# A change to a kernel

A Trainium2 kernel in raw Bass. Each change is traced through the code before it is run; then its result is given, and at the end why.

## The inputs

From the reference program:

~~~python
D_MODEL = 1024
BATCH = 1
SEQ = 1024
DEPTH = 2
GRID_W = 64
CTX_LEN = 256
EPS = 1e-6
NEG_INF = -1e30
HEAD_DIM = 64
N_Q_HEADS = (D_MODEL // 2) // HEAD_DIM
N_KV_HEADS = N_Q_HEADS // 4
Q_GROUP = N_Q_HEADS // N_KV_HEADS
WINDOW = 128
BLOCK = 128
ROPE_BASE = 10000.0
ATT_WIDTH = N_Q_HEADS * HEAD_DIM
KV_WIDTH = N_KV_HEADS * HEAD_DIM
GM_WIDTH = D_MODEL // 2
GM_GROUPS = 8
GM_GROUP_DIM = GM_WIDTH // GM_GROUPS
CHUNK = 128
Q_END = ATT_WIDTH
KV_END = Q_END + 2 * KV_WIDTH
IN_WIDTH = KV_END + 2 * GM_WIDTH
MIX_WIDTH = ATT_WIDTH + GM_WIDTH
POOL_SIZES = (2, 4, 8, 16)
POOL_GROUPS = len(POOL_SIZES)
POOL_GROUP_DIM = D_MODEL // POOL_GROUPS
D_FF_DENSE = 256 * ((8 * D_MODEL // 3 + 255) // 256)
N_EXPERTS = 8
TOP_K = 2
D_FF_EXPERT = 7 * D_MODEL // 2
N_EVEN = (DEPTH + 1) // 2
N_ODD = DEPTH // 2
kernel_name = "hybrid_window_gmlp_pool_moe_dit"
_drawn_inputs = setup_inputs
def setup_inputs(seed: int = 0) -> dict:
    key = jax.random.key(seed)
    ks = jax.random.split(key, 24)
    D = D_MODEL
    f32 = jnp.float32
    nrm = lambda k, shp, s: jax.random.normal(k, shp, f32) * s
    return {
        "x": nrm(ks[0], (BATCH, SEQ, D), 1.0),
        "c": nrm(ks[1], (BATCH, D), 1.0),
        "ctx": nrm(ks[2], (BATCH, CTX_LEN, D), 1.0),
        "c_ctx": nrm(ks[3], (D,), 1.0),
        "w_ada": nrm(ks[4], (DEPTH, D, 6 * D), D ** -0.5),
        "b_ada": nrm(ks[5], (DEPTH, 6 * D), 0.02),
        "w_in": nrm(ks[6], (N_EVEN, D, IN_WIDTH), D ** -0.5),
        "attn_sink": nrm(ks[7], (N_EVEN, N_Q_HEADS), 1.0),
        "gm_gain": 1.0 + nrm(ks[8], (N_EVEN, GM_WIDTH), 0.1),
        "gm_w_s": nrm(ks[9], (N_EVEN, GM_GROUPS, CHUNK, CHUNK), CHUNK ** -0.5),
        "gm_b_s": 1.0 + nrm(ks[10], (N_EVEN, GM_GROUPS, CHUNK), 0.1),
        "w_out": nrm(ks[11], (N_EVEN, MIX_WIDTH, D), MIX_WIDTH ** -0.5),
        "ffn_w_gate": nrm(ks[12], (N_EVEN, D, D_FF_DENSE), D ** -0.5),
        "ffn_w_up": nrm(ks[13], (N_EVEN, D, D_FF_DENSE), D ** -0.5),
        "ffn_w_down": nrm(ks[14], (N_EVEN, D_FF_DENSE, D), D_FF_DENSE ** -0.5),
        "pool_w": nrm(ks[15], (N_ODD, POOL_GROUPS, POOL_GROUP_DIM, POOL_GROUP_DIM), POOL_GROUP_DIM ** -0.5),
        "pool_scale": 1.0 + nrm(ks[16], (N_ODD, D), 0.1),
        "router_w": nrm(ks[17], (N_ODD, D, N_EXPERTS), D ** -0.5),
        "moe_w_gate": nrm(ks[18], (N_ODD, N_EXPERTS, D, D_FF_EXPERT), D ** -0.5),
        "moe_w_up": nrm(ks[19], (N_ODD, N_EXPERTS, D, D_FF_EXPERT), D ** -0.5),
        "moe_w_down": nrm(ks[20], (N_ODD, N_EXPERTS, D_FF_EXPERT, D), D_FF_EXPERT ** -0.5),
        "final_gain": 1.0 + nrm(ks[21], (D,), 0.1),
    }
def setup_inputs(seed=0):
    import zlib
    import numpy as np
    out = dict(_drawn_inputs(seed))
    spreads = {}
    factors = {'attn_sink': 31.127}
    for name, (base, spread) in spreads.items():
        noise = np.random.default_rng([zlib.crc32(name.encode()), seed]).standard_normal(out[name].shape)
        drawn = base * np.exp(spread * noise) if base else spread * noise
        out[name] = __import__('jax').numpy.asarray(drawn.astype(out[name].dtype))
    for name, factor in factors.items():
        out[name] = (out[name] * factor).astype(out[name].dtype)
    return out
~~~

## The kernel

This version passes the check below. Parts that the changes do not touch are left out, as marked.

~~~python
from contextlib import ExitStack
import numpy as np
import concourse.bass as bass
from concourse import mybir
P = 128
D = 1024
SEQ = 1024
CTX_LEN = 256
DEPTH = 2
GRID_W = 64
EPS = 1e-6
NEG_INF = -1e30
HEAD = 64
# ... lines 14 to 30 left out
TX = SEQ // P
TC = CTX_LEN // P
# ... lines 33 to 35 left out
TILES_PASS = TOKENS // P
EARLY_TILES = 3
# ... lines 38 to 43 left out
def constants():
    f = np.float32
    out = {"ident": np.eye(P, dtype=f), "ones": np.ones((P, P), f)}
    axis = HEAD // 2
# ... lines 48 to 78 left out
    def sem(name):
        used.append(nc.alloc_semaphore(f"{phase}_{name}"))
        return used[-1]
    ctx.callback(clear)
    return sem
def modulation_phase(nc, mod, dram, keep, first_load):
# ... lines 85 to 87 left out
    with ctx:
        def sb(n, s, d=F):
            return ctx.enter_context(nc.sbuf_tensor(f"mod_{n}", s, d))
# ... lines 91 to 95 left out
        sem = phase_semaphores(nc, ctx, "mod")
# ... lines 97 to 104 left out
        square = sb("square", [P, D])
# ... lines 106 to 113 left out
        small_ld, x_ld = sem("small_ld"), [sem(f"x_ld{i}") for i in range(3)]
# ... lines 115 to 117 left out
        squared, rooted, inverted, normed, eps_ok = (sem(n) for n in ("squared", "rooted", "inverted", "normed", "eps_ok"))
        turned, whole, rounded, split = sem("turned"), sem("whole"), sem("rounded"), sem("split")
        CHUNKS = 2 * D // 512
        GROUPS = [(0, 4, 0), (4, 4, 0), (TX, TC, 2)]
        block = ctx.enter_context(nc.Block())
        @block.sync
        def _(sp):
            sp.dma_start(c_col[:, 0, :], mod["c"].rearrange("a (k p) -> p (a k)", p=P)).then_inc(small_ld, 16)
            sp.dma_start(c_col[:, 1, :], mod["c_ctx"].rearrange("(k p) -> p k", p=P)).then_inc(small_ld, 16)
            sp.dma_start(keep["ident"][:, :], dram["ident"]).then_inc(small_ld, 16)
            x_tiles = mod["x"].rearrange("a (t p) d -> p (a t) d", p=P)
            def load_w(n):
                s = slice(n * 512, (n + 1) * 512)
                sp.dma_start(w_sb[n % WBUF][:, :, :], mod["w_ada"][0, :, s].rearrange("(k p) f -> p k f", p=P))\
                  .then_inc(w_ld[n % WBUF], 16)
                sp.dma_start(b_sb[n % WBUF][:, :], mod["b_ada"][0, s].partition_broadcast(P)).then_inc(w_ld[n % WBUF], 16)
            for n in range(WBUF):
                load_w(n)
            sp.dma_start(x_sb[:, 0:4, :], x_tiles[:, 0:4, :]).then_inc(x_ld[0], 16)
            sp.wait_ge(wide_out, 1)
            load_w(WBUF)
            sp.dma_start(x_sb[:, 4:TX, :], x_tiles[:, 4:TX, :]).then_inc(x_ld[1], 16)
            sp.dma_start(x_sb[:, TX:TX + TC, :], mod["ctx"].rearrange("a (t p) d -> p (a t) d", p=P)).then_inc(x_ld[2], 16)
            first_load(sp)
# ... lines 142 to 181 left out
        def _(act):
            act.wait_ge(small_ld, 48)
            act.activation(c_silu[:, :, :], c_col[:, :, :], ACT.Silu).then_inc(silu, 1)
            act.wait_ge(eps_ok, 1)
            for g, (first, tiles, _) in enumerate(GROUPS):
                act.wait_ge(x_ld[g], 16)
                for t in range(first, first + tiles):
                    if t:
                        act.wait_ge(squared, t)
                    act.activation(square[:, :], x_sb[:, t, :], ACT.Square, accum_out=sums[:, t:t + 1]).then_inc(squared, 1)
                act.wait_ge(squared, first + tiles)
                act.activation(root[:, first:first + tiles], sums[:, first:first + tiles], ACT.Sqrt, scale=1.0 / D,
                               bias=eps[:, 0:1]).then_inc(rooted, 1)
            act.wait_ge(col_out, CHUNKS)
            i = 0
            for first, tiles, col in GROUPS:
                w = tiles * P
                for k in range(KD):
                    act.wait_ge(turned, i + 1)
                    if i >= 2:
                        act.wait_ge(split, i - 1)
                    act.activation(x_full[:, i % 2, 0:w], turn_ps[i % 3][:, 0:w], ACT.Identity,
                                   scale=keep["attn_cols"][:, col, k:k + 1], bias=keep["attn_cols"][:, col + 1, k:k + 1])\
                       .then_inc(whole, 1)
                    act.wait_ge(whole, i + 1)
                    act.activation(keep["x_hi"][:, k, first * P:first * P + w], x_full[:, i % 2, 0:w], ACT.Copy)\
                       .then_inc(rounded, 1)
                    i += 1
        @block.vector
        def _(dve):
# ... lines 212 to 231 left out
            def normalize(g):
                first, tiles, _ = GROUPS[g]
# ... lines 234 to 254 left out
def projection_phase(nc, w_in, w_ada, dram, keep):
# ... lines 256 to 258 left out
    with ctx:
        def sb(n, s, d=F):
            return ctx.enter_context(nc.sbuf_tensor(f"proj_{n}", s, d))
# ... lines 262 to 266 left out
        sem = phase_semaphores(nc, ctx, "proj")
        W = 256
# ... lines 269 to 278 left out
        square = sb("square", [P, W])
# ... lines 280 to 286 left out
        summed, pick_ok, vec_mm, vec_out = (sem(n) for n in ("summed", "pick_ok", "vec_mm", "vec_out"))
        tab_ld, raw_ld = sem("tab_ld"), [sem(f"raw_ld{i}") for i in range(2)]
        rounded, split, mm, turned, turned_out, ready, chain, squared = (
# ... lines 290 to 302 left out
        block = ctx.enter_context(nc.Block())
        @block.sync
        def _(sp):
            rows = w_in.rearrange("a (k p) f -> p (a k) f", p=P)
            for i, piece in enumerate(PIECES):
                if i >= 2:
                    sp.wait_ge(mm, last_unit[i - 2] + 1)
                to, done = raw[i % 2], raw_ld[i % 2]
                at = {"q0": 0, "q1": W, "kv": Q_END, "u0": KV_END, "u1": KV_END + W, "v0": KV_END + 2 * W,
                      "v1": KV_END + 3 * W}[piece]
                if i > 0:
                    sp.dma_start(to[:, :, :], rows[:, :, at:at + W]).then_inc(done, 16)
                if i == 0:
                    sp.dma_start(cos[:, :, :], dram["cos"].rearrange("(t p) f -> p t f", p=P)).then_inc(tab_ld, 16)
                    sp.dma_start(sin[:, :, :], dram["sin"].rearrange("(t p) f -> p t f", p=P)).then_inc(tab_ld, 16)
# ... lines 318 to 406 left out
        def _(dve):
            chain_n = [0]
            def link(ins):
                chain_n[0] += 1
                ins.then_inc(chain, 1)
                dve.wait_ge(chain, chain_n[0])
# ... lines 413 to 447 left out
            for u, (i, t) in enumerate(UNITS):
# ... lines 449 to 463 left out
                if PIECES[i] != "kv":
                    rotate(u, t, 4)
                    whole = with_cos[:, :].rearrange("p (h f) -> p h f", h=4)
# ... lines 467 to 475 left out
                whole = with_cos[:, 0:P].rearrange("p (h f) -> p h f", h=2)
# ... lines 477 to 484 left out
        def _(pool):
            pool.memset(keep["pick"][:, :], 0.0).then_inc(pick_ok, 1)
            pool.wait_ge(pick_ok, 1)
            pool.memset(keep["pick"][:, VEC_ROWS - 1:VEC_ROWS], 1.0).then_inc(pick_ok, 1)
            for j in range(MOD_LOADS):
                layer, vec = REST_VECTORS[j // 2]
                if j >= 2:
                    pool.wait_ge(summed, (j - 1) * KD // 2)
                rows = slice(j % 2 * D // 2, (j % 2 + 1) * D // 2)
                pool.dma_start(w_mod[j % 2][:, :, :], w_ada[layer, rows, vec * D:(vec + 1) * D].rearrange("(k p) f -> p k f", p=P))\
                    .then_inc(w_mod_ld[j % 2], 16)
            pool.wait_ge(vec_out, 1)
            pool.wait_ge(turned_out, len(turns))
def attention_phase(nc, sink, w_ada, dram, keep):
# ... lines 499 to 501 left out
    with ctx:
        def sb(n, s, d=F):
            return ctx.enter_context(nc.sbuf_tensor(f"att_{n}", s, d))
        def ps(n, s):
            return ctx.enter_context(nc.psum_tensor(f"att_{n}_ps", s, F))
        sem = phase_semaphores(nc, ctx, "att")
# ... lines 508 to 513 left out
        w_mod_ld, summed = [sem(f"w_mod_ld{i}") for i in range(2)], sem("summed")
# ... lines 515 to 526 left out
        ld, made, scored, chain, minus_ok, exp_ok = (sem(n) for n in ("ld", "made", "scored", "chain", "minus", "exp"))
        turned, copied, valued, scaled, inverse_ok, written = (
# ... lines 529 to 534 left out
        block = ctx.enter_context(nc.Block())
        @block.sync
        def _(sp):
            sp.dma_start(prob[0][:, 0:3 * P], dram["mask"]).then_inc(ld, 16)
            sp.dma_start(sinks[:, :], sink[0, :].partition_broadcast(P)).then_inc(ld, 16)
            def load_mod(j):
                layer, vec = VECTORS[j // 2]
                if j >= 2:
                    sp.wait_ge(summed, (j - 1) * KD // 2)
                rows = slice(j % 2 * D // 2, (j % 2 + 1) * D // 2)
                sp.dma_start(w_mod[j % 2][:, :, :], w_ada[layer, rows, vec * D:(vec + 1) * D].rearrange("(k p) f -> p k f", p=P))\
                  .then_inc(w_mod_ld[j % 2], 16)
            for j in range(2 * len(VECTORS)):
                load_mod(j)
        @block.tensor
        def _(pe):
# ... lines 551 to 578 left out
            def value(g, quarter):
# ... lines 580 to 587 left out
                tiles = [(j, TX + j) for j in range(TC)] + [(TC + j, first // P + j) for j in range((last - first) // P)]
# ... lines 589 to 605 left out
        def _(dve):
            chain_n = [0]
            def link(ins):
                chain_n[0] += 1
                ins.then_inc(chain, 1)
                dve.wait_ge(chain, chain_n[0])
# ... lines 612 to 656 left out
        def _(act):
            act.wait_ge(ld, 32)
            act.activation(ident_r[:, :], keep["ident"][:, :], ACT.Copy).then_inc(made, 1)
            act.activation(mask_r[:, :], prob[0][:, 0:3 * P], ACT.Copy).then_inc(made, 1)
            def exps(s):
                n, h = STEPS[s]
                first, last, _ = band(n)
                b, less, keys = s % 3, minus[n % 2][:, h:h + 1], last - first + CTX
                act.wait_ge(minus_ok, s + 1)
                if s >= PROBS:
                    act.wait_ge(turned, s - PROBS + 1)
                act.activation(sink_exp[b][:, :], sinks[:, h:h + 1], ACT.Exp, bias=less)
                act.activation(prob[s % PROBS][:, 0:keys], score_ps[s % 2][:, FAR:FAR + keys], ACT.Exp, bias=less,
                               accum_out=sums[b][:, :]).then_inc(exp_ok, 1)
            def copy_turned(s):
                n, h = STEPS[s]
                first, last, _ = band(n)
                g, h, keys = s // GROUP, s % GROUP, last - first + CTX
                act.wait_ge(turned, s + 1)
                if g >= 2:
                    act.wait_ge(valued, g - 1)
                act.activation(prob_t[g % 2][:, 0:keys // P, h, :],
                               turn_ps[:, FAR:FAR + keys].rearrange("p (a q) -> p a q", q=P), ACT.Copy).then_inc(copied, 1)
            S = len(STEPS)
            for s in range(S + 3):
                if s >= 3:
                    copy_turned(s - 3)
                if s < S:
                    exps(s)
        @block.gpsimd
        def _(pool):
            for s, (n, h) in enumerate(STEPS):
                first, last, _ = band(n)
                row = prob[s % PROBS][:, 0:last - first + CTX]
                pool.wait_ge(inverse_ok, s + 1)
                pool.tensor_scalar(row, row, inverse[s % 3][:, 0:1], None, ALU.mult).then_inc(scaled, 1)
def mixer_output_phase(nc, b_ada, gm, ffn_w, dram, keep):
# ... lines 694 to 696 left out
    with ctx:
        def sb(n, s, d=F):
            return ctx.enter_context(nc.sbuf_tensor(f"mix_{n}", s, d))
# ... lines 700 to 704 left out
        sem = phase_semaphores(nc, ctx, "mix")
        GM = D // 2
# ... lines 707 to 717 left out
        gain = sb("gain", [P, GM])
# ... lines 719 to 733 left out
        w_s_ld, gain_ld, vec_ld, bias_ld, x_ld = sem("w_s_ld"), sem("gain_ld"), sem("vec_ld"), sem("bias_ld"), [sem(f"x_ld{i}") for i in range(2)]
# ... lines 735 to 737 left out
        w_turned, w_copied, summed, rooted, rstd_ok, v_ok, mixed, gm_ok = (
            sem(n) for n in ("w_turned", "w_copied", "summed", "rooted", "rstd_ok", "v_ok", "mixed", "gm_ok"))
        turned, cat_rounded, cat_split, y_mm, y_read, x_ok, squared, s_root, s_rstd, x_normed = (
# ... lines 741 to 750 left out
        block = ctx.enter_context(nc.Block())
        x_tiles = gm["x"].rearrange("a (t p) d -> (a t) p d", p=P)
        @block.sync
        def _(sp):
# ... lines 755 to 757 left out
            for b in range(BLOCKS):
                k = slice(b * KB, (b + 1) * KB)
                sp.dma_start(w_raw[:, k, :], blocks[:, k, :]).then_inc(w_ld[b], 16)
                if b == 0:
                    at = 0
                    for layer, vectors in ((0, range(2, 6)), (1, range(6))):
                        rows = b_ada[layer, vectors[0] * D:(vectors[-1] + 1) * D].rearrange("(r d) -> r d", d=512)
# ... lines 765 to 790 left out
        def _(pool):
            pool.memset(first[:, :, :], 0.0).then_inc(made, 1)
            pool.wait_ge(made, 1)
            pool.memset(first[0:1, 0, :], 1.0)
            pool.memset(first[0:2, 1, :], 1.0).then_inc(made, 1)
            pool.wait_ge(made, 2)
            pool.memset(first[0:1, 1, :], 0.0).then_inc(made, 1)
# ... lines 798 to 992 left out
def pool_phase(nc, pool_scale, ident, dram, keep):
# ... lines 994 to 996 left out
    with ctx:
        def sb(n, s, d=F):
            return ctx.enter_context(nc.sbuf_tensor(f"pool_{n}", s, d))
# ... lines 1000 to 1004 left out
        sem = phase_semaphores(nc, ctx, "pool")
# ... lines 1006 to 1017 left out
        square = [sb(f"square{i}", [P, D])[:, :] for i in range(2)]
# ... lines 1019 to 1027 left out
        mod_ld, out_ld, added = (sem(n) for n in ("mod_ld", "out_ld", "added"))
        x_st = keep["pool_stored"]
        x_ld = [sem(f"x_ld{t}") for t in range(TX)]
        squared, rooted, ready = ([sem(f"{n}{i}") for i in range(2)] for n in ("squared", "rooted", "ready"))
        h_rounded, h_split, tables_ok, band_ok = sem("h_rounded"), sem("h_split"), sem("tables_ok"), sem("band_ok")
        chain, eps_ok, scaled_ok, h_ok, diffed, copied, y_mm, y_read, x_ok, normed = (
            sem(n) for n in ("chain", "eps_ok", "scaled_ok", "h_ok", "diffed", "copied", "y_mm", "y_read", "x_ok", "normed"))
        block = ctx.enter_context(nc.Block())
        @block.sync
        def _(sp):
            for t in (*range(READY, TX), *range(READY)):
                sp.dma_start(x[:, t, :], dram["x2"][t * P:(t + 1) * P, :]).then_inc(x_ld[t], 16)
                if t == READY:
                    for i, to in enumerate((shift, scale)):
                        sp.dma_start(to[:, :], dram["pool_mod"][i, :].partition_broadcast(P)).then_inc(mod_ld, 16)
            sp.dma_start(gate[:, :], dram["pool_mod"][2, :].partition_broadcast(P)).then_inc(out_ld, 16)
            sp.dma_start(scales[:, :], pool_scale[0, :].partition_broadcast(P)).then_inc(out_ld, 16)
            for t in range(TX):
                sp.wait_ge(normed, t + 1)
                sp.dma_start(dram["x3"][t * P:(t + 1) * P, :], x[:, t, :]).then_inc(x_st, 16)
                sp.dma_start(dram["xn"][t * P:(t + 1) * P, :], x_norm[:, t, :]).then_inc(x_st, 16)
# ... lines 1049 to 1099 left out
        def _(act):
            def sum_squares(which, t):
                i = which * TX + t
                n = t if which else t - READY
                if n:
                    act.wait_ge(squared[which], n)
                act.activation(square[which], x[:, t, :], ACT.Square, accum_out=sums[:, i:i + 1]).then_inc(squared[which], 1)
                act.wait_ge(squared[which], n + 1)
                act.activation(root[:, i:i + 1], sums[:, i:i + 1], ACT.Sqrt, scale=1.0 / D, bias=eps[:, 0:1]).then_inc(rooted[which], 1)
# ... lines 1109 to 1129 left out
            def norm(t):
                act.wait_ge(x_ok, t + 1)
                sum_squares(1, t)
                act.wait_ge(ready[1], t + 1)
# ... lines 1134 to 1140 left out
            act.wait_ge(eps_ok, 1)
# ... lines 1142 to 1156 left out
        def _(dve):
            chain_n = [0]
            def link(ins):
                chain_n[0] += 1
                ins.then_inc(chain, 1)
                dve.wait_ge(chain, chain_n[0])
            def norm(which, t):
                i = which * TX + t
                n = t if which else t - READY
                dve.wait_ge(rooted[which], n + 1)
                dve.reciprocal(rstd[:, i:i + 1], root[:, i:i + 1]).then_inc(ready[which], 1)
                dve.wait_ge(ready[which], n + 1)
# ... lines 1169 to 1176 left out
            def add_dense(t):
                dve.wait_ge(x_ld[t], 16)
# ... lines 1179 to 1182 left out
            dve.memset(eps[:, :], EPS).then_inc(eps_ok, 1)
# ... lines 1184 to 1195 left out
            for t in range(TX):
# ... lines 1197 to 1202 left out
                if t == 0:
                    dve.wait_ge(out_ld, 32)
                if t < READY:
                    dve.wait_ge(x_ld[t], 16)
# ... lines 1207 to 1219 left out
def routing_phase(nc, router_w, dram, keep):
    F, I = mybir.dt.float32, mybir.dt.int32
    ACT, ALU, AX = mybir.ActivationFunctionType, mybir.AluOpType, mybir.AxisListType
    ctx = ExitStack()
    with ctx:
        def sb(n, s, d=F):
            return ctx.enter_context(nc.sbuf_tensor(f"route_{n}", s, d))
# ... lines 1227 to 1231 left out
        sem = phase_semaphores(nc, ctx, "route")
        E = N_EXPERTS
        router = sb("router", [P, KD, E])
        before = sb("before", [P, P])
# ... lines 1236 to 1246 left out
        either = sb("either", [P, TX, E])
# ... lines 1248 to 1259 left out
        M = MAX_PASSES_PAD
        started, ended, here, part, counts = (sb(n, [P, M, E]) for n in ("started", "ended", "here", "part", "counts"))
# ... lines 1262 to 1279 left out
        ld, turned, h_ok, logit_mm, chain, exp_ok, either_ok, ranked, placed, listed = (
            sem(n) for n in ("ld", "turned", "h_ok", "logit_mm", "chain", "exp_ok", "either_ok", "ranked",
                             "placed", "listed"))
        gap_ok, logit_t_mm, logit_t_out, router_ld = (sem(n) for n in ("gap_ok", "logit_t_mm", "logit_t_out", "router_ld"))
        block = ctx.enter_context(nc.Block())
        @block.sync
        def _(sp):
            sp.dma_start(router[:, :, :], router_w.rearrange("a (k p) e -> p (a k) e", p=P)).then_inc(router_ld, 16)
            for to, name in ((before[:, :], "before"), (ones[:, :], "ones"), (keep["tokens"][:, :], "tokens")):
                sp.dma_start(to, dram[name]).then_inc(ld, 16)
            sp.dma_start(expert_of[:, :], dram["count_up"][0:E].partition_broadcast(P)).then_inc(ld, 16)
            sp.dma_start(pass_of[:, :], dram["count_up"][0:M].partition_broadcast(P)).then_inc(ld, 16)
            sp.dma_start(width_of[:, :], dram["width_starts"].partition_broadcast(P)).then_inc(ld, 16)
            sp.dma_start(half_of[:, :], dram["half_starts"].partition_broadcast(P)).then_inc(ld, 16)
            sp.dma_start(spare_starts[:, :], dram["spare_starts"].partition_broadcast(P)).then_inc(ld, 16)
            sp.dma_start(lanes[:, :], dram["lanes"].partition_broadcast(P)).then_inc(ld, 16)
            sp.dma_start(tile_starts[:, :], dram["tile_starts"].partition_broadcast(P)).then_inc(ld, 16)
            sp.wait_ge(keep["pool_stored"], 32 * TX)
        @block.tensor
        def _(pe):
# ... lines 1300 to 1323 left out
            pe.wait_ge(ld, 16 * 10)
# ... lines 1325 to 1334 left out
        def _(act):
            for i in range(2 * KD):
                k = i % KD
                act.wait_ge(turned, i + 1)
                act.activation(h[i][:, :], turn_ps[i % 3][:, :], ACT.Identity, scale=keep["moe_cols"][:, 0, k:k + 1],
                               bias=keep["moe_cols"][:, 1, k:k + 1]).then_inc(h_ok, 1)
            act.wait_ge(gap_ok, 1)
            act.activation(gap_exp[:, :], gap[:, :], ACT.Exp).then_inc(exp_ok, 1)
        @block.vector
        def _(dve):
            chain_n = [0]
            def link(ins):
                chain_n[0] += 1
                ins.then_inc(chain, 1)
                dve.wait_ge(chain, chain_n[0])
# ... lines 1350 to 1355 left out
            dve.wait_ge(ld, 16 * 10)
# ... lines 1357 to 1389 left out
            link(dve.tensor_scalar(small["gap2"][:, :], small["half"][:, :], float(-ROUND), float(TOKENS), ALU.mult, ALU.add))
            link(dve.tensor_tensor(small["gap2"][:, :], small["gap2"][:, :], small["over"][:, :], ALU.mult))
            link(dve.tensor_scalar(small["room"][:, :], small["gap2"][:, :], -1.0, float(TOKENS), ALU.mult, ALU.add))
# ... lines 1393 to 1397 left out
            link(dve.tensor_tensor(picked[:, :, :], picked[:, :, :], over_tiles(small["gap2"][:, :]), ALU.mult))
            link(dve.tensor_tensor(ranks[:, :, :], ranks[:, :, :], picked[:, :, :], ALU.add))
            link(dve.scalar_tensor_tensor(slots[:, :, :], over_tiles(starts[:, :]), float(TOKENS), ranks[:, :, :],
                                          ALU.mult, ALU.add))
            for i in range(TOP_K):
                link(dve.tensor_tensor(picked[:, :, :], slots[:, :, :], chosen[i][:, :, :], ALU.mult))
# ... lines 1404 to 1410 left out
            link(dve.scalar_tensor_tensor(lane_no[:, :], tile_no[:, :], float(-P), slot_row, ALU.mult, ALU.add))
            dve.tensor_tensor(in_tile[:, :, 1, :], hot[:, :, :],
                              keep["weight"][:, :, :].rearrange("p i t -> p (i t)").unsqueeze(2).to_broadcast([P, M2, L]), ALU.mult)
# ... lines 1414 to 1418 left out
            dve.tensor_tensor(in_tile[:, :, 0, :], in_tile[:, :, 0, :], hot[:, :, :], ALU.mult)
# ... lines 1420 to 1426 left out
            link(dve.tensor_tensor(part[:, :, :], by_expert(starts[:, :]), by_pass, ALU.subtract))
            dve.tensor_tensor(here[:, :, :], started[:, :, :], ended[:, :, :], ALU.mult)
            link(dve.tensor_tensor(counts[:, :, :], part[:, :, :], by_expert(small["room"][:, :]), ALU.mult))
            link(dve.tensor_tensor(counts[:, :, :], counts[:, :, :], by_expert(chose), ALU.add))
            link(dve.tensor_tensor(counts[:, :, :], counts[:, :, :], by_expert(small["room"][:, :]), ALU.min))
            link(dve.tensor_tensor(counts[:, :, :], counts[:, :, :], here[:, :, :], ALU.mult))
            dve.reduce_sum(count[:, :], counts[:, :, :], AX.X)
            link(dve.tensor_tensor(part[:, :, :], here[:, :, :], by_expert(expert_of[:, :]), ALU.mult))
            dve.reduce_sum(table_f[:, 0, :], part[:, :, :], AX.X)
            link(dve.tensor_tensor(above[:, :, :], count[:, :].unsqueeze(2).to_broadcast([P, M, len(WIDTHS)]),
                                   width_of[:, :].unsqueeze(1).to_broadcast([P, M, len(WIDTHS)]), ALU.is_gt))
            link(dve.reduce_sum(table_f[:, 1, :], above[:, :, :], AX.X))
            link(dve.tensor_copy(table_f[:, 0, M - 1:M], ends[:, E - 1:E]))
            dve.tensor_copy(keep["table"][:, :, :], table_f[0:1, :, :])
            dve.wait_ge(listed, 1)
# ... lines 1442 to 1448 stand in the diff
    with ctx:
# ... lines 1450 to 1500 stand in the diff
                act.wait_ge(squared, t + 1)
# ... lines 1502 to 1514 stand in the diff
    passes, C = shape
    gate_w, up_w, down_w = weights
    ctx = ExitStack()
    with ctx:
        def sb(n, s, d=F):
            return ctx.enter_context(nc.sbuf_tensor(f"{name}_{n}", s, d))
        def ps(n):
            return ctx.enter_context(nc.psum_tensor(f"{name}_{n}", [P, TOKENS], F))
        def in_place(n, s):
            raw = nc.alloc_sbuf_tensor_at(f"{name}_raw_{n}", s, F, offset=nc.sbuf_base)
            return sb(n, s, R), raw
        sem = phase_semaphores(nc, ctx, name)
# ... lines 1527 to 1552 left out
        x_loaded, all_stored = (sem(n) for n in ("x_ld", "all_st"))
# ... lines 1554 to 1572 left out
        def wait_stored(eng, p, t):
            if table is not None or p:
                eng.wait_ge(y_stored[t], p * 16 + S0)
# ... lines 1576 to 1580 left out
        block = ctx.enter_context(nc.Block())
# ... lines 1582 to 1651 left out
        def _(sp):
# ... lines 1653 to 1667 left out
            def expert_of(p):
                if table is None:
                    return 0
                return sp.value_load(table[0:1, 0, bass.ds(p, 1)], min_val=0, max_val=gate_w.shape[0] - 1)
# ... lines 1672 to 1688 left out
        def _(pool):
# ... lines 1690 to 1699 left out
            def load_pooled():
                pool.memset(pooled["early_eps"][:, :], EPS).then_inc(pool_ready, 1)
                for t in range(TILES_PASS):
                    pool.wait_ge(y_stored[t], 16)
                    if t >= 2:
                        pool.dma_start(y_out[:, t, :], pool_mod[t - 2, :].partition_broadcast(P)).then_inc(pool_mod_ld, 16)
# ... lines 1706 to 1708 left out
            def scatter_result(p):
                pool.wait_ge(u_done, (p + 1) * C * FB + 1 + U0)
                for t in range(TILES_PASS):
# ... lines 1712 to 1715 left out
                    pool.sem_inc(scattered, 1)
                    results.add(pool, t, y_out[:, t, :]).then_inc(y_stored[t], 16)
            def name_rows(p):
                for t in range(TILES_PASS):
                    pool.wait_ge(y_stored[t], p * 16 + S0)
                results.name_rows(pool, p).then_inc(weighed, 1)
                pool.wait_ge(weighed, p + 1)
            def last_pass(p):
                name_rows(p)
# ... lines 1725 to 1731 stand in the diff
            def one_pass(p):
                if table is not None:
                    name_rows(p)
                if has_next(p):
                    fetch(p + 1)
                if aside and p == 0:
                    for to, rows in aside:
                        pool.dma_start(to, rows).then_inc(aside_ld, 16)
                if table is not None:
                    scatter_result(p)
# ... lines 1742 to 1745 left out
            if table is not None:
# ... lines 1747 to 1749 left out
                for t, rows in enumerate(results.spare_rows):
                    pool.dma_start(rows, y_out[0:1, t, :]).then_inc(y_stored[t], 16)
            if table is None:
                for stored in early["x_st"]:
                    pool.wait_ge(stored, X_STORED)
                each_pass(pool, one_pass)
            else:
                with pool.Fori(0, passes - 1) as p:
                    follows = pool.value_load(table[0:1, 1, bass.ds(p + 1, 1)], min_val=0, max_val=len(WIDTHS))
# ... lines 1759 to 1765 left out
        def _(pe):
# ... lines 1767 to 1788 left out
            def hidden(p, c, par, width, narrow):
# ... lines 1790 to 1792 left out
                for f in range(FB):
                    for bank, w_hi, w_lo, split, freed, done in (
# ... lines 1795 to 1802 left out
                        last.then_inc(done, 1)
# ... lines 1804 to 1820 left out
            def turn_result(p, width, narrow):
                tiles = -(-width // P)
                if narrow:
                    pe.wait_ge(y_whole, p + 1)
                for t in range(tiles):
# ... lines 1826 to 1828 left out
                    for half in range(2):
# ... lines 1830 to 1836 left out
                        last.then_inc(y_turned, KD - (2 * tiles - 1) if final else 1)
# ... lines 1838 to 1916 left out
        def _(act):
            act.sem_inc(silu_done, H0)
            act.sem_inc(y_left, O0)
            def round_up(n, par, raw, hi, loaded, rounded, freed, count):
                act.wait_ge(freed, count)
                act.wait_ge(loaded[par], (n - par) * 8 + 16)
# ... lines 1923 to 1966 left out
            def pass_of_few(p, load_width):
                act.wait_ge(y_turned, p * KD + T0)
                act.dma_start(gate_all, gate_row.partition_broadcast(P)).then_inc(gate_loaded, 16)
# ... lines 1970 to 1984 left out
            def one_pass(p, width, narrow, load_width):
# ... lines 1986 to 2028 left out
                tiles = -(-width // P)
                for t in range(TILES_PASS):
                    if t < tiles:
# ... lines 2032 to 2035 left out
                        act.activation(y_out[:, t, 0:D // 2], y_ps[2 * t % 4][:, :], ACT.Copy, scale=weight_at(t))\
                           .then_inc(y_left, TILES_PASS - tiles + 1 if t == tiles - 1 else 1)
# ... lines 2038 to 2051 left out
        def _(dve):
# ... lines 2053 to 2084 left out
            def whole(p, c, f, width, narrow):
# ... lines 2086 to 2099 left out
            def add(p, c, db, cols, first=False):
# ... lines 2101 to 2106 left out
                else:
                    dve.wait_ge(y_added, (n - 1) * KD + db + 1 + A0)
                    dve.scalar_tensor_tensor(y_t[:, db, 0:cols], y_ps[db % 4][:, 0:cols], gate,
                                             y_t[:, db, 0:cols], ALU.mult, ALU.add).then_inc(y_added, 1)
# ... lines 2111 to 2114 left out
            def whole_few(p, c, par):
# ... lines 2116 to 2118 left out
                dve.tensor_tensor(gated, gated, g_ps[par][:, CHUNK_FF:2 * CHUNK_FF], ALU.mult).then_inc(h_whole, FB)
# ... lines 2120 to 2149 left out
            def one_pass(p, width, narrow, load_width):
# ... lines 2151 to 2155 left out
                def step(c, par, share=2, rest_next=True):
# ... lines 2157 to 2173 left out
                    if share == 1:
                        dve.wait_ge(y_turned, p * KD + T0)
                        if early is not None and p == 0:
                            for stored in early["x_st"]:
                                dve.wait_ge(stored, X_STORED)
# ... lines 2179 to 2225 left out
                tiles = -(-width // P)
                for t in range(tiles):
# ... lines 2228 to 2231 left out
                    dve.tensor_scalar(y_out[:, t, D // 2:D], y_ps[(2 * t + 1) % 4][:, :], weight_at(t), None, ALU.mult)\
                       .then_inc(y_right, TILES_PASS - tiles + 1 if t == tiles - 1 else 1)
# ... lines 2234 to 2245 left out
def backbone(nc, a, tables, out):
    F, R, I = mybir.dt.float32, mybir.dt.float32r, mybir.dt.int32
    dram = dict(tables)
    for name, shape, dtype in (("pool_mod", [4, D], F), ("x2", [SEQ, D], F), ("x3", [SEQ + TOKENS, D], F),
                               ("xn", [SEQ + TOKENS, D], F)):
        dram[name] = nc.dram_tensor(f"scratch_{name}", shape, dtype).ap()
    outer = ExitStack()
    with outer:
        outer.enter_context(nc.allow_non_contiguous_dma(reason="small vectors and tables, one number to a partition"))
        def sb(stack, n, s, d=F):
            return stack.enter_context(nc.sbuf_tensor(n, s, d))
        keep = {
            "ident": sb(outer, "ident", [P, P]),
            "ffn_cols": sb(outer, "ffn_cols", [P, 3, KD]),
            "moe_cols": sb(outer, "moe_cols", [P, 3, KD]),
            "weight": sb(outer, "weight", [P, TOP_K, TX]),
            "token_of": sb(outer, "token_of", [P, LISTED_TILES], I),
            "weight_of": sb(outer, "weight_of", [P, LISTED_TILES]),
            "row_now": sb(outer, "row_now", [P, TILES_PASS], I),
# ... lines 2265 to 2269 left out
        picked = outer.enter_context(nc.semaphore("picked"))
        gathered = outer.enter_context(nc.semaphore("gathered"))
        named = outer.enter_context(nc.semaphore("named"))
        keep["x_st"] = [outer.enter_context(nc.semaphore(f"x_st{i}")) for i in range(2)]
        keep["ffn_first_ld"] = outer.enter_context(nc.semaphore("ffn_first_ld"))
        right, right_short, left, tokens_side = ExitStack(), ExitStack(), ExitStack(), ExitStack()
        with left:
            keep["attn_cols"] = left.enter_context(nc.sbuf_tensor("attn_cols", [P, 4, KD], F))
            keep["c_silu"] = left.enter_context(nc.sbuf_tensor("c_silu", [P, 2, KD], F))
            with right:
                with tokens_side:
# ... lines 2281 to 2284 left out
                    keep["first_ld"] = outer.enter_context(nc.semaphore("first_ld"))
# ... lines 2286 to 2314 left out
        def tile_rows(y):
            return lambda p, t: y[bass.ds((p * TILES_PASS + t) * P, P), :]
# ... lines 2317 to 2320 left out
        with pooling:
            keep["dense_rows"] = sb(pooling, "dense_rows", [P, TILES_PASS, D])
            keep["pool_stored"] = pooling.enter_context(nc.semaphore("pool_stored"))
# ... lines 2324 to 2329 left out
            for name, shape in (("pool_band", [P, groups, 3, P]),
                                ("pool_weights", [P, groups, wide // P, wide])):
                keep[name] = sb(pooling, name, shape)
# ... lines 2333 to 2346 left out
        def slot_tile(pool, p, t, to):
            if t == 0:
                pool.tensor_copy(keep["token_now"][:, :], keep["token_of"][:, bass.ds(p * TILES_PASS, TILES_PASS)]).then_inc(picked, 1)
                pool.wait_ge(picked, p + 1)
            pool.sem_inc(gathered, 1)
            rows = bass.IndirectOffsetOnAxis(ap=keep["token_now"][:, t:t + 1], axis=0)
            if type(p) is int:
                return pool.indirect_dma_start(to, None, dram["xn"], rows)
            return pool.indirect_dma_start(to, None, dram["xn"][0:SEQ, :], rows, bounds_check=SEQ - 1, oob_is_err=False)
        class results:
            weight_now = keep["weight_now"]
            spare_rows = [dram["x3"][SEQ + t:SEQ + t + 1, :] for t in range(TILES_PASS)]
            @staticmethod
            def name_rows(pool, p):
                here = bass.ds(p * TILES_PASS, TILES_PASS)
                pool.tensor_copy(keep["row_now"][:, :], keep["token_of"][:, here]).then_inc(named, 1)
                pool.wait_ge(named, p + 1)
                return pool.tensor_copy(keep["weight_now"][:, :], keep["weight_of"][:, here])
            @staticmethod
            def take(pool, t, to):
                pool.sem_inc(gathered, 1)
# ... lines 2368 to 2376 stand in the diff
                                               rows, None, bounds_check=SEQ - 1, oob_is_err=False, compute_op=mybir.AluOpType.add)
# ... lines 2378 to 2387 stand in the diff
def kernel(**inputs):
    import concourse.bacc as bacc
    from concourse.bass_utils import run_bass_kernel_spmd
    nc = bacc.Bacc("TRN2", target_bir_lowering=False, num_devices=1, dynamic_dma_scratch_size=8192)
    arrays, aps, tables = {}, {}, {}
    def declare(name, a):
        arrays[name] = a
        return nc.dram_tensor(name, a.shape, mybir.dt.from_np(a.dtype), kind="ExternalInput").ap()
    for name in _INS:
        aps[name] = declare(f"in_{name}", np.ascontiguousarray(inputs[name]))
# ... lines 2398 to 2402 left out
    return r.results[0]["out"]
~~~

## The check

Each version is built for the chip and then run in the instruction-level simulator with its race detector on. The run must end, and the outputs must be finite and agree with the reference within bounds. A version can fail by a data race, a semaphore race, a deadlock, NaN or inf, wrong values, a read of memory that it has not written, or a refusal by the build. The simulator fills memory that was never written with NaN and refuses most reads of bytes that still belong to an earlier tile. The race detector takes semaphore waits and drains, with what follows from them, as order. Queue order serves between TensorE's matmuls and transposes, except in the row-tile case below; on another engine it does not order a compute instruction's write after an earlier compute instruction's read, whatever the distance. It also counts as data races, when nothing orders them, two engines on one PSUM bank and 32-partition quadrant, reads included; two matmuls from different row tiles of one tiling mode into one bank and quadrant; and two Pool instructions in which different Q7 cores both read or both write the same 16 partitions, the cores being counted from each operand's start partition. A wait on an engine's compute instruction covers its earlier compute instructions. Most reads of SBUF or PSUM bytes last written under another tensor's name are refused, padding included.

## Change 1, to the kernel above

~~~diff
--- before.py
+++ after.py
@@ -1442,7 +1442,7 @@
             dve.scalar_tensor_tensor(keep["token_of"][:, :], list_ps[:, 0:LISTED_TILES], token_f[:, 0:1], spare_starts[:, :],
                                      ALU.add, ALU.add)
             dve.tensor_copy(keep["weight_of"][:, :], list_ps[:, LISTED_TILES:2 * LISTED_TILES])
-def output_phase(nc, final_gain, dram, keep, out):
+def output_phase(nc, keep, out):
     F, I = mybir.dt.float32, mybir.dt.int32
     ACT, ALU = mybir.ActivationFunctionType, mybir.AluOpType
     ctx = ExitStack()
@@ -1450,51 +1450,30 @@
         def sb(n, s, d=F):
             return ctx.enter_context(nc.sbuf_tensor(f"out_{n}", s, d))
         sem = phase_semaphores(nc, ctx, "out")
-        EARLY = keep["out_early"].shape[1]
-        N = TX + TILES_PASS
-        gain = sb("gain", [P, D])
-        late = sb("late", [P, TX - EARLY, D])
+        N = TILES_PASS
+        gain = keep["out_gain"]
         square = [sb(f"square{i}", [P, D]) for i in range(2)]
         sums, root, rstd = (sb(n, [P, N]) for n in ("sums", "root", "rstd"))
         eps, warm = sb("eps", [P, 1]), sb("warm", [P, 1])
-        ld, eps_ok, squared, rooted, ready, done = (sem(n) for n in ("ld", "eps_ok", "squared", "rooted", "ready", "done"))
-        x_ld = keep["early_ld"] + [sem(f"x_ld{t}") for t in range(EARLY, TX)]
-        stored, summed, written = sem("stored"), sem("summed"), sem("written")
-        x = ([keep["out_early"][:, t, :] for t in range(EARLY)] + [late[:, t, :] for t in range(TX - EARLY)]
-             + [keep["moe_y"][:, t, :] for t in range(TILES_PASS)])
+        eps_ok, squared, rooted, ready, done, summed, written = (
+            sem(n) for n in ("eps_ok", "squared", "rooted", "ready", "done", "summed", "written"))
+        x = [keep["moe_y"][:, t, :] for t in range(N)]
         block = ctx.enter_context(nc.Block())
-        def wait_row(eng, t):
-            if t < TX:
-                eng.wait_ge(x_ld[t], 16)
-            else:
-                eng.wait_ge(summed, t - TX + 1)
-        @block.sync
-        def _(sp):
-            sp.dma_start(gain[:, :], final_gain.partition_broadcast(P)).then_inc(ld, 16)
-            for t in range(EARLY, TX):
-                sp.dma_start(x[t], dram["x3"][t * P:(t + 1) * P, :]).then_inc(x_ld[t], 16)
-            rows = out.rearrange("a (t p) d -> (a t) p d", p=P)
-            for t in range(TX):
-                sp.wait_ge(done, t + 1)
-                sp.dma_start(rows[t], x[t]).then_inc(stored, 16)
-            sp.wait_ge(stored, 16 * TX)
         @block.gpsimd
         def _(pool):
-            for t in range(TILES_PASS):
-                pool.tensor_tensor(x[TX + t], x[TX + t], keep["moe_rows"][:, t, :], ALU.add).then_inc(summed, 1)
-            pool.wait_ge(stored, 16 * TX)
+            pool.wait_ge(keep["out_st"], 16 * TX)
             whole = out.rearrange("a s d -> (a s) d")
-            for t in range(TILES_PASS):
-                pool.wait_ge(done, TX + t + 1)
-                pool.indirect_dma_start(whole, bass.IndirectOffsetOnAxis(ap=keep["row_now"][:, t:t + 1], axis=0), x[TX + t], None,
+            for t in range(N):
+                pool.wait_ge(done, t + 1)
+                pool.indirect_dma_start(whole, bass.IndirectOffsetOnAxis(ap=keep["row_now"][:, t:t + 1], axis=0), x[t], None,
                                         bounds_check=SEQ - 1, oob_is_err=False).then_inc(written, 16)
-            pool.wait_ge(written, 16 * TILES_PASS)
+            pool.wait_ge(written, 16 * N)
         @block.scalar
         def _(act):
             act.wait_ge(eps_ok, 1)
             act.activation(warm[:, :], eps[:, :], ACT.Sqrt)
             for t in range(N):
-                wait_row(act, t)
+                act.wait_ge(summed, t + 1)
                 if t >= 2:
                     act.wait_ge(squared, t - 1)
                 act.activation(square[t % 2][:, :], x[t], ACT.Square, accum_out=sums[:, t:t + 1]).then_inc(squared, 1)
@@ -1502,13 +1481,19 @@
                 act.activation(root[:, t:t + 1], sums[:, t:t + 1], ACT.Sqrt, scale=1.0 / D, bias=eps[:, 0:1]).then_inc(rooted, 1)
         @block.vector
         def _(dve):
+            def add_rows(t):
+                dve.tensor_tensor(x[t], x[t], keep["moe_rows"][:, t, :], ALU.add).then_inc(summed, 1)
             dve.memset(eps[:, :], EPS).then_inc(eps_ok, 1)
-            dve.wait_ge(ld, 16)
+            dve.wait_ge(keep["gain_ld"], 16)
+            add_rows(0)
+            add_rows(1)
             for t in range(N):
                 dve.wait_ge(rooted, t + 1)
                 dve.reciprocal(rstd[:, t:t + 1], root[:, t:t + 1]).then_inc(ready, 1)
                 dve.wait_ge(ready, t + 1)
                 dve.scalar_tensor_tensor(x[t], x[t], rstd[:, t:t + 1], gain[:, :], ALU.mult, ALU.mult).then_inc(done, 1)
+                if t + 2 < N:
+                    add_rows(t + 2)
 def expert_mlp_phase(nc, name, shape, weights, columns, ident, rows_of, y_rows, table, aside=None, gate_row=None, results=None, y_out=None, x_rows=None, early=None, pooled=None, x2=None, pool_mod=None):
     F, R = mybir.dt.float32, mybir.dt.float32r
     ACT, ALU, AX = mybir.ActivationFunctionType, mybir.AluOpType, mybir.AxisListType
@@ -1725,7 +1710,7 @@
                 pool.wait_ge(x_turned, p * KD + X0)
                 for t in range(TILES_PASS):
                     results.take(pool, t, x_rows[:, t, :]).then_inc(x_loaded, 16)
-                results.load_early(pool)
+                results.finish_rows(pool)
                 for t in range(TILES_PASS):
                     pool.wait_ge(y_left, p * TILES_PASS + t + 1 + O0)
                     pool.wait_ge(y_right, p * TILES_PASS + t + 1 + O0)
@@ -2368,9 +2353,52 @@
                 return pool.indirect_dma_start(to, None, dram["x3"][0:SEQ, :], bass.IndirectOffsetOnAxis(ap=keep["row_now"][:, t:t + 1], axis=0),
                                                bounds_check=SEQ - 1, oob_is_err=False)
             @staticmethod
-            def load_early(pool):
-                for t, loaded in enumerate(keep["early_ld"]):
-                    pool.dma_start(keep["out_early"][:, t, :], dram["x3"][t * P:(t + 1) * P, :]).then_inc(loaded, 16)
+            def finish_rows(pool):
+                ALU = mybir.AluOpType
+                tiles, square, gain = keep["out_early"][:, 0:2, :], keep["out_early"][:, 2, :], keep["out_gain"]
+                mean, guess, part = (keep["out_norm"][:, i * TX:(i + 1) * TX] for i in range(3))
+                whole = out.rearrange("a (t p) d -> (a t) p d", p=P)
+                chain_n = [0]
+                def link(ins):
+                    chain_n[0] += 1
+                    ins.then_inc(keep["out_chain"], 1)
+                    pool.wait_ge(keep["out_chain"], chain_n[0])
+                def load(n):
+                    if n >= TX + 2:
+                        pool.wait_ge(keep["out_st"], 16 * (n - TX - 1))
+                    t = n % TX
+                    pool.dma_start(tiles[:, n % 2, :], dram["x3"][t * P:(t + 1) * P, :]).then_inc(keep["out_ld"][n % 2], 16)
+                pool.dma_start(gain[:, :], a["final_gain"].partition_broadcast(P)).then_inc(keep["gain_ld"], 16)
+                load(0)
+                load(1)
+                for t in range(TX):
+                    x = tiles[:, t % 2, :]
+                    pool.wait_ge(keep["out_ld"][t % 2], 16 * (t // 2 + 1))
+                    link(pool.tensor_tensor(square, x, x, ALU.mult))
+                    load(t + 2)
+                    width = D // 2
+                    while width > 1:
+                        link(pool.tensor_tensor(square[:, 0:width], square[:, 0:width], square[:, width:2 * width], ALU.add))
+                        width //= 2
+                    link(pool.tensor_tensor(mean[:, t:t + 1], square[:, 0:1], square[:, 1:2], ALU.add))
+                link(pool.tensor_scalar(mean, mean, 1.0 / D, EPS, ALU.mult, ALU.add))
+                link(pool.tensor_copy(part, mean.bitcast(mybir.dt.int32)))
+                link(pool.tensor_scalar(part, part, -0.5, float(0x5F3759DF), ALU.mult, ALU.add))
+                link(pool.tensor_copy(guess.bitcast(mybir.dt.int32), part))
+                for _ in range(4):
+                    link(pool.tensor_tensor(part, guess, guess, ALU.mult))
+                    link(pool.tensor_tensor(part, part, mean, ALU.mult))
+                    link(pool.tensor_scalar(part, part, -0.5, 1.5, ALU.mult, ALU.add))
+                    link(pool.tensor_tensor(guess, guess, part, ALU.mult))
+                pool.wait_ge(keep["gain_ld"], 16)
+                for t in range(TX):
+                    x = tiles[:, t % 2, :]
+                    pool.wait_ge(keep["out_ld"][t % 2], 16 * ((t + TX) // 2 + 1))
+                    link(pool.tensor_scalar(x, x, guess[:, t:t + 1], None, ALU.mult))
+                    link(pool.tensor_tensor(x, x, gain[:, :], ALU.mult))
+                    pool.dma_start(whole[t], x).then_inc(keep["out_st"], 16)
+                    if t and t + 1 < TX:
+                        load(TX + t + 1)
             @staticmethod
             def add(pool, t, rows):
                 return pool.indirect_dma_start(dram["x3"][0:SEQ, :], bass.IndirectOffsetOnAxis(ap=keep["row_now"][:, t:t + 1], axis=0),
@@ -2378,10 +2406,13 @@
         experts = tuple(w.rearrange("a e r c -> (a e) r c") for w in (a["moe_w_gate"], a["moe_w_up"], a["moe_w_down"]))
         keep["moe_rows"], keep["moe_y"] = (sb(outer, n, [P, TILES_PASS, D]) for n in ("moe_rows", "moe_y"))
         keep["out_early"] = sb(outer, "out_early", [P, EARLY_TILES, D])
-        keep["early_ld"] = [outer.enter_context(nc.semaphore(f"early_ld{t}")) for t in range(EARLY_TILES)]
+        keep["out_gain"] = sb(outer, "out_gain", [P, D])
+        keep["out_norm"] = sb(outer, "out_norm", [P, 3 * TX])
+        keep["out_ld"] = [outer.enter_context(nc.semaphore(f"out_ld{i}")) for i in range(2)]
+        keep["gain_ld"], keep["out_st"], keep["out_chain"] = (outer.enter_context(nc.semaphore(n)) for n in ("gain_ld", "out_st", "out_chain"))
         expert_mlp_phase(nc, "moe", (MAX_PASSES, FF_EXPERT // CHUNK_FF), experts, keep["moe_cols"], keep["ident"], slot_tile,
                          None, keep["table"], None, dram["pool_mod"][3, :], results, keep["moe_y"], x_rows=keep["moe_rows"])
-        output_phase(nc, a["final_gain"], dram, keep, out)
+        output_phase(nc, keep, out)
 _INS = ["x", "c", "ctx", "c_ctx", "w_ada", "b_ada", "w_in", "attn_sink", "gm_gain", "gm_w_s", "gm_b_s", "w_out",
         "ffn_w_gate", "ffn_w_up", "ffn_w_down", "pool_w", "pool_scale", "router_w",
         "moe_w_gate", "moe_w_up", "moe_w_down", "final_gain"]
~~~

### Trace

1. The diff, in order.
 - `output_phase` drops `final_gain` and `dram`. N goes from TX + TILES_PASS to TILES_PASS. `gain`, `late`, `ld`, `x_ld` and `stored` go, and `gain` becomes `keep["out_gain"]`.
 - The sync block goes: gain load, x3 loads, stores of TX rows. Pool no longer adds; it waits on `out_st` at 16*TX and scatters.
 - Scalar waits on `summed`. Vector now does the adds in `add_rows`, and waits on `gain_ld`.
 - `last_pass` calls `finish_rows` in place of `load_early`.
 - `finish_rows` is new: Pool loads x3 tiles twice through two slots of `out_early`, squares into slot 2, computes a reciprocal root in `out_norm`, scales, and stores to `out`. Semaphores: `out_ld[0..1]`, `gain_ld`, `out_st`, `out_chain`.
 - `backbone` allocates these: `out_gain` 4096 bytes, `out_norm` 96 bytes a partition.

2. Removed waits. `wait_ge(ld, 16)` is replaced by `gain_ld` at 16, met by one DMA. `x_ld` guarded reads that are gone. `stored >= 16*TX` becomes `out_st >= 128` before the scatter, and 8 stores give exactly 128. That wait uses the full total, so no mixture of increments can meet it early. The scatter into `out` is ordered after all row stores.

3. Output phase on Vector and Scalar. `add_rows(0)` and `add_rows(1)` bring `summed` to 1 and 2. Scalar waits `summed >= t+1` and squares x[t]. Vector waits `rooted >= 1`, which follows the linked square, so rewriting x[0] is behind Scalar's read; `done` follows. `add_rows(2)` touches another tile. For t=3, its add comes at the end of trip 1. No cycle: add t+2 needs only rooted t+1. Closed by `dve.wait_ge(rooted, t + 1)`. The reciprocal's read-after-write is covered by `ready`.

4. Are `moe_rows` complete when Vector reads them? `take` increments `x_loaded`, whose last wait is in lines not printed. The former Pool add also read them with no local wait. The phase boundary did not move, though the reader's engine did. `add` and `name_rows` order x3: `name_rows` waits `y_stored[t] >= p*16+S0` for every t before `finish_rows` runs, so earlier scatters to x3 have landed before its loads.

5. Sum loop. `load(0)`, `load(1)` fill slots 0 and 1. At t=0, the wait is out_ld[0] >= 16; `link(square = x*x)` waits for completion, then `load(2)` overwrites slot 0. At t=3: out_ld[1] >= 16*2; loads 1 and 3 made 32, and load 5 is issued only afterwards. At t=7: out_ld[1] >= 64, then load(9). Each `out_ld` has at most one DMA in flight, so its thresholds are exact.

6. Tree. Width 512 adds 0:512 and 512:1024; then 256, 128, 64, 32, 16, 8, 4, 2. At width 2, columns 0:2 gain 2:4, width becomes 1 and the loop ends; mean = column 0 + column 1. All 1024 squares are counted once. Each step is linked, which also covers cross-instruction order on Pool.

7. Root. mean*1/D + EPS. Copying the int32 view to float gives the bit pattern as a number; times -0.5 plus 0x5F3759DF, converted to int32 and viewed as float, is the usual first guess. Its low-bit rounding near 1.6e9 is harmless. Four Newton steps, guess*(1.5 - 0.5*mean*guess²), converge well inside fp32. Each read-after-write is linked. All operands are SBUF, legal for Pool. Is `guess` read as float after being written through an int32 view? Both are views of `out_norm`, same name, so its bytes are written.

8. Final loop loads. t=0 waits out_ld[0] >= 16*5 = 80: loads 0, 2, 4, 6, 8 give 80. t=1 waits out_ld[1] >= 80: loads 1, 3, 5, 7, 9. t=7: out_ld[1] >= 128, with load 15 the eighth on slot 1. Load n fetches tile n%8, so load(10) is tile 2 into slot 0. Counts agree.

9. Final loop stores, against slot reuse. At t=0: scale x, gain, `pool.dma_start(whole[0], x).then_inc(out_st, 16)`; `if t` skips the load. At t=1: store 1 is issued onto the same `out_st`. Only then does `load(10)` execute `pool.wait_ge(keep["out_st"], 16 * (10 - 8 - 1))`, that is 16. Does 16 mean that store 0 is done? Two stores are in flight, each giving sixteen +1 steps from sixteen independent engines. Sixteen may be, say, ten from store 0 and six from store 1. The Trainium skill's DMA page states this case: two DMAs in flight on one semaphore let a threshold pass before the earlier has fully landed, and completion is not ordered between DMAs by queue.

10. Does something else order store 0 before that wait? Between the issue of store 0 and load(10) stand out_ld[1] >= 80 and two links on the slot 1 tensor. Neither waits on `out_st`. The links are compute completions, and out_ld[1] concerns load 9. So store 0 has no separate completion edge.

11. Next trips. t=2: store 2 is issued, load(11) waits 32. t=6: store 6 issued, load(15) waits 96 with seven stores, 112 possible. The first of the six waits, that of load(10), is ambiguous. The consequence is load(10) writing slot 0 without a wait that shows store 0 done. The root fault is in the semaphore: a wait which different increments can meet.

12. Does the printed kernel use such a wait elsewhere? `raw_ld[i % 2]`, `out_ld[i]`, `y_stored[t]` and per-tile `x_ld` keep one semaphore per in-flight slot, while `small_ld`, `ld`, `stored` are waited on at the full total. This partial threshold is new.

13. Deadlock in `last_pass`? `finish_rows` waits only on its own DMAs and chain; the totals reached are 128 for `out_st` and 124 for the chain (88+4+16+16). Afterwards `y_left` and `y_right` come from engines that need nothing from `finish_rows` in the printed lines. Space grows by 4192 bytes and the total cannot be formed from printed lines.

14. Weighing. Arithmetic, tile indices and output phase hold. The one fault is the `out_st` partial threshold of load(10) with a later store in flight, present on every schedule at t=1 of the final loop. The ambiguous wait precedes the reload of slot 0, so a semaphore race should be met first, with a data race on `out_early` as the second reading.

Verdict before the run: it fails with a semaphore race (chance of passing: 8 in 100).

### Result

The version failed with a semaphore race.

~~~text
SemaphoreRace: Pool (I-10687) waits for semaphore $111 out_st >= 16, which can be met by Pool (I-10679) (incremented it to 16) and also by Pool (I-10685) (incremented it to 32): on hardware the wait may pass after either.
~~~

## Trying a fix

Steps 9 to 11 found this fault. On `$111 out_st`, I-10679 is likely store 0, I-10685 store 1, and I-10687 the wait at 16 in `load(10)`. Each slot's stores need their own semaphore, with the scatter waiting for both totals.

~~~diff
--- before.py
+++ after.py
@@ -1462,5 +1462,6 @@
         @block.gpsimd
         def _(pool):
-            pool.wait_ge(keep["out_st"], 16 * TX)
+            for row_st in keep["out_st"]:
+                pool.wait_ge(row_st, 8 * TX)
             whole = out.rearrange("a s d -> (a s) d")
             for t in range(N):
@@ -2366,5 +2367,5 @@
                 def load(n):
                     if n >= TX + 2:
-                        pool.wait_ge(keep["out_st"], 16 * (n - TX - 1))
+                        pool.wait_ge(keep["out_st"][n % 2], 16 * ((n - TX) // 2))
                     t = n % TX
                     pool.dma_start(tiles[:, n % 2, :], dram["x3"][t * P:(t + 1) * P, :]).then_inc(keep["out_ld"][n % 2], 16)
@@ -2397,5 +2398,5 @@
                     link(pool.tensor_scalar(x, x, guess[:, t:t + 1], None, ALU.mult))
                     link(pool.tensor_tensor(x, x, gain[:, :], ALU.mult))
-                    pool.dma_start(whole[t], x).then_inc(keep["out_st"], 16)
+                    pool.dma_start(whole[t], x).then_inc(keep["out_st"][t % 2], 16)
                     if t and t + 1 < TX:
                         load(TX + t + 1)
@@ -2410,5 +2411,6 @@
         keep["out_norm"] = sb(outer, "out_norm", [P, 3 * TX])
         keep["out_ld"] = [outer.enter_context(nc.semaphore(f"out_ld{i}")) for i in range(2)]
-        keep["gain_ld"], keep["out_st"], keep["out_chain"] = (outer.enter_context(nc.semaphore(n)) for n in ("gain_ld", "out_st", "out_chain"))
+        keep["out_st"] = [outer.enter_context(nc.semaphore(f"out_st{i}")) for i in range(2)]
+        keep["gain_ld"], keep["out_chain"] = (outer.enter_context(nc.semaphore(n)) for n in ("gain_ld", "out_chain"))
         expert_mlp_phase(nc, "moe", (MAX_PASSES, FF_EXPERT // CHUNK_FF), experts, keep["moe_cols"], keep["ident"], slot_tile,
                          None, keep["table"], None, dram["pool_mod"][3, :], results, keep["moe_y"], x_rows=keep["moe_rows"])
~~~

`load(10)` waits for 16 on `out_st[0]`, where only store 0 has been issued; `load(15)` waits for 48 on `out_st[1]`, after stores 1, 3 and 5. The next store on each slot is issued after that wait. Four stores give 64, which is 8 * TX, on each semaphore before the scatter. One more semaphore is used. The remaining risk is a fault hidden behind the first, above all in the unprinted waits on `x_loaded` before Vector reads `moe_rows`. Chance of passing: 85 in 100.

The patched version passed the check.

The pass confirms the split: no other fault showed, and the version was not run on a chip. It cures the fault and adds no order beyond what the old thresholds were meant to give. Each reload waits for the store that last read its slot, and a later store can stay in flight on the other slot. Nothing of the change is given up, and no other printed wait needs the same mending. The pass also settles the forecast's doubt about `x_loaded`, which rested on left-out lines.

## Why change 1 failed

The deciding rule stands in the Trainium skill's page on DMA bandwidth and descriptors: two DMAs in flight on one semaphore can together fill a count before the earlier has landed. Before the change each row had its own tile and `stored` was waited on only at the full total. The wait at 16 therefore does not show that store 0 has finished. Within one ring a later packet's write still comes after an earlier packet's read, but nothing is ordered across engines. On a chip, `load(10)` could overwrite bytes of slot 0 that store 0 has yet to read only where the packets for those bytes go through different engines, and wrong rows would then reach `out` (not run).

The trace in hindsight. The forecast was right, and step 9 decided it. Step 10 ruled out another ordering edge, and step 11 gave the counts of the later waits, up to 96 against a possible 112 for `load(15)`. The recount of the chain agrees with step 13.

The run did not report the data race on `out_early` named second, and the patched version does not have it. Its pass, in the simulator, also settles the doubts over the arithmetic, the views, the space and the deadlock. Step 4 rested partly on left-out lines for `x_loaded`, and step 13 for the space total and the other engines.

To carry over. When a change streams stores through a few reused slots, compare each partial threshold on a shared DMA semaphore with the stores already issued at that wait. If one that the threshold does not count can be in flight and nothing else shows the counted ones done, give each slot its own semaphore, issue that store only after the wait, or wait for the full total.
